# A change to a kernel

A Trainium2 kernel in Tile for eight cores. Each change is traced through the code before it is run; then its result is given, and at the end why.

## The inputs

From the reference program:

~~~python
D_MODEL = 1024
BATCH = 1
SEQ = 128
DEPTH = 2
DEC_BATCH = 1
DEC_SEQ = 512
PAST_LEN = 128
GRID_W = 64
POS_BASE = 10000.0
EPS = 1e-6
N_MOD = 9
D_FF = 2816
N_HEADS_A = 16
HEAD_DIM_A = 64
D_INNER_A = N_HEADS_A * HEAD_DIM_A
N_GROUPS_A = 2
D_STATE = 128
CONV_A = 5
SSD_CHUNK = 128
D_XBC = D_INNER_A + 2 * N_GROUPS_A * D_STATE
POOL_WINDOWS = (2, 4, 8, 16)
N_POOL_GROUPS = len(POOL_WINDOWS)
POOL_GROUP_DIM = 128
D_POOL = N_POOL_GROUPS * POOL_GROUP_DIM
D_IN_EVEN = D_INNER_A + D_XBC + 2 * N_HEADS_A + D_POOL
D_OUT_EVEN = D_INNER_A + D_POOL
N_HEADS_C = 8
MLP_CHUNK = 128
D_C = 1024
HEAD_DIM_C = D_C // N_HEADS_C
D_D = 1024
CONV_D = 31
D_IN_ODD = 2 * D_C + 2 * D_D
D_OUT_ODD = D_C + D_D
N_EVEN = (DEPTH + 1) // 2
N_ODD = DEPTH // 2
kernel_name = 'hybrid_ssd_pool_gmlp_conformer_diffusion_step'
_first_inputs = setup_float32
_narrow_inputs = setup_float32
~~~

The reference program's inputs, by name, type and shape, before any split over the cores:

~~~text
x_prompt: bfloat16 [1, 128, 1024]
x_sample: bfloat16 [1, 512, 1024]
c: bfloat16 [1, 1024]
state_ssd: bfloat16 [1, 1, 2, 16, 64, 128]
c_ctx: bfloat16 [1024]
w_mod: bfloat16 [2, 1024, 9216]
b_mod: bfloat16 [2, 9216]
norm_g: bfloat16 [2, 3, 1024]
ffn_w_gate: bfloat16 [2, 2, 1024, 2816]
ffn_w_up: bfloat16 [2, 2, 1024, 2816]
ffn_w_down: bfloat16 [2, 2, 2816, 1024]
ev_w_in: bfloat16 [1, 1024, 3104]
ev_conv_w: bfloat16 [1, 5, 1536]
ev_conv_b: bfloat16 [1, 1536]
ev_dt_bias: bfloat16 [1, 2, 16]
ev_a_log: bfloat16 [1, 2, 16]
ev_d_skip: bfloat16 [1, 16]
ev_ssd_norm_g: bfloat16 [1, 1024]
ev_pool_w: bfloat16 [1, 4, 128, 128]
ev_pool_scale: bfloat16 [1, 512]
ev_w_out: bfloat16 [1, 1536, 1024]
od_w_in: bfloat16 [1, 1024, 4096]
od_v_ln_g: bfloat16 [1, 1024]
od_v_ln_b: bfloat16 [1, 1024]
od_sp_w: bfloat16 [1, 8, 128, 128]
od_sp_b: bfloat16 [1, 8, 128]
od_dw_w: bfloat16 [1, 31, 1024]
od_dw_b: bfloat16 [1, 1024]
od_cn_g: bfloat16 [1, 1024]
od_cn_b: bfloat16 [1, 1024]
od_w_out: bfloat16 [1, 2048, 1024]
final_norm_g: bfloat16 [1024]
~~~

## The kernel

This version passes the check below. Parts that the changes do not touch are left out, as marked.

~~~python
import math
import numpy as np
import concourse.bass as bass
from concourse import mybir
BF = mybir.dt.bfloat16
F32 = mybir.dt.float32
I32 = mybir.dt.int32
ACT = mybir.ActivationFunctionType
OP = mybir.AluOpType
AX = mybir.AxisListType
ALL = ("core_a", "core_b", "hbm")
GROUPS = [list(range(8))]
D, FF, T = 1024, 2816, 640
FL = FF // 8
EPS = 1e-6
CHUNKS = (("A", 0, 384), ("B", 384, 640))
WINDOWS = (2, 4, 8, 16)
def input_shard_spec():
    return {
        "x_prompt": (None, None, ALL),
        "x_sample": (None, None, ALL),
        "c": (None, ALL),
# ... lines 23 to 42 left out
    }
def _segs(c0, c1):
    out = []
    if c0 < 128:
        out.append((0, 128 - c0, 0))
    if c1 > 128:
        out.append((max(c0, 128) - c0, c1 - c0, 1))
    return out
def _pos_table():
    q = D // 4
    freqs = np.exp(-math.log(10000.0) * np.arange(q, dtype=np.float32) / q).astype(np.float32)
    t = np.arange(512)
    ar = (t // 64).astype(np.float32)[:, None] * freqs
    ac = (t % 64).astype(np.float32)[:, None] * freqs
    pos = np.concatenate([np.sin(ar), np.cos(ar), np.sin(ac), np.cos(ac)], axis=-1)
    return np.ascontiguousarray(pos.T.astype(np.float32)).reshape(8, 128, 512)
def _band_table():
    def full(L, w):
        t = np.arange(L)
        lo = np.clip(t - w // 2, 0, L)
        hi = np.clip(t - w // 2 + w, 0, L)
        s = np.arange(L)[:, None]
        m = ((s >= lo) & (s < hi)).astype(np.float32) / (hi - lo).astype(np.float32)
        return m - np.eye(L, dtype=np.float32)
    out = np.zeros((8, 128, 6, 128), np.float32)
    for r in range(8):
# ... lines 69 to 75 left out
        out[r, :, 5] = b[256:384, 128:256]
    return out
def kernel(tc, ins, outs):
    nc = tc.nc
# ... lines 80 to 85 left out
    consts = np.stack([eye, tri, tri.T], axis=1)
    const_bf_d = nc.inline_tensor(np.ascontiguousarray(consts).astype(bf), name="const_bf")
    eye_d = nc.inline_tensor(eye, name="eye_f32")
    with (
        tc.sbuf_pool(name="per", bufs=1) as per,
# ... lines 91 to 93 left out
    ):
        V, S, P, PE = nc.vector, nc.scalar, nc.gpsimd, nc.tensor
        def mm(bufs=5):
            return ps.tile([128, 512], F32, name="mm", tag="mm", bufs=bufs)
        def ac(dt=F32, n=512):
            return ps.tile([128, n], dt, name="ac", tag="ac", bufs=3)
        last_pe = [None]
        def matmul(out, lhsT, rhs, start, stop):
            last_pe[0] = PE.matmul(out, lhsT, rhs, start=start, stop=stop)
        pending = []
        def pump(n=1):
            for _ in range(n):
                if not pending:
                    return
                inst = pending.pop(0)()
                if last_pe[0] is not None:
                    tc.add_manual_dep(
                        inst.ins,
                        last_pe[0].ins.name,
                        mybir.DependencyInfo(mybir.DependencyClass.Sync, mybir.DependencyReason.DATA),
                        reason="paced load",
                    )
        cb = per.tile([128, 3, 128], BF, name="cb")
        ident = cb[:, 0, :]
        identf = per.tile([128, 128], F32, name="identf")
        csb = per.tile([128, 2], BF, name="csb")
        nc.sync.dma_start(out=csb[:, 0:1], in_=ins["c_ctx"][:].unsqueeze(1))
        nc.sync.dma_start(out=csb[:, 1:2], in_=ins["c"][0, :].unsqueeze(1))
        wm = {}
        def load_wm(l, j0, j1):
            t = wk.tile([128, 3 * D], BF, name="wm", tag="wm", bufs=3)
            wm[(l, j0)] = t
            return nc.sync.dma_start(out=t[:], in_=ins["w_mod"][l, :, j0 * D:j1 * D])
        load_wm(0, 0, 3)
        nc.sync.dma_start(out=cb[:], in_=const_bf_d[:, :, :])
        xtok = per.tile([128, 5, 128], BF, name="xtok")
        nc.sync.dma_start(out=xtok[:, 0, :], in_=ins["x_prompt"][0])
        nc.sync.dma_start(out=xtok[:, 1:5, :], in_=ins["x_sample"][0].rearrange("(n p) d -> p n d", p=128))
        rows = per.tile([128, 128], BF, name="rows")
        V.memset(rows[:], 0.0)
        dsl = bass.ds(pid * 128, 128)
        nc.sync.dma_start(out=rows[0:6, :], in_=ins["norm_g"].rearrange("l s d -> (l s) d"))
        nc.sync.dma_start(out=rows[6:7, :], in_=ins["final_norm_g"][:].unsqueeze(0))
        nc.sync.dma_start(
            out=rows[7:25, :],
            in_=ins["b_mod"].rearrange("l (j d) -> (l j) d", d=D)[:, dsl],
        )
        pos = per.tile([128, 512], F32, name="pos")
        nc.sync.dma_start(
            out=pos[:], in_=pos_d[:, :, :].rearrange("r p t -> (r p) t")[bass.ds(pid * 128, 128), :]
        )
        grp = pid // 4
        nc.sync.dma_start(out=rows[25:30, :], in_=ins["ev_conv_w"][0][:, dsl])
        nc.sync.dma_start(out=rows[30:35, :], in_=ins["ev_conv_w"][0][:, bass.ds(grp * 128 + 1024, 128)])
        nc.sync.dma_start(out=rows[35:40, :], in_=ins["ev_conv_w"][0][:, bass.ds(grp * 128 + 1280, 128)])
        nc.sync.dma_start(out=rows[40:41, :], in_=ins["ev_conv_b"][:, dsl])
        nc.sync.dma_start(out=rows[41:42, :], in_=ins["ev_conv_b"][:, bass.ds(grp * 128 + 1024, 128)])
        nc.sync.dma_start(out=rows[42:43, :], in_=ins["ev_conv_b"][:, bass.ds(grp * 128 + 1280, 128)])
        nc.sync.dma_start(out=rows[43:44, :], in_=ins["ev_ssd_norm_g"][:, :])
        half = pid // 2
        nc.sync.dma_start(out=rows[44:45, :], in_=ins["ev_pool_scale"][:, bass.ds(half * 128, 128)])
        nc.sync.dma_start(out=rows[45:76, :], in_=ins["od_dw_w"][0])
        for i, nme in enumerate(("od_dw_b", "od_cn_g", "od_cn_b", "od_v_ln_g", "od_v_ln_b")):
            nc.sync.dma_start(out=rows[76 + i:77 + i, :], in_=ins[nme][:, :])
        nc.sync.dma_start(out=identf[:], in_=eye_d[:, :])
        ones = per.tile([128, 1], BF, name="ones")
        V.memset(ones[:], 1.0)
        wg, wu, wd = {}, {}, {}
        def decl_ffn(l, s):
            k = (l, s)
            wg[k] = per.tile([128, 8, FL], BF, name=f"wg{l}{s}", tag="wg", bufs=2)
            wu[k] = per.tile([128, 8, FL], BF, name=f"wu{l}{s}", tag="wu", bufs=2)
            wd[k] = per.tile([128, 3, D], BF, name=f"wd{l}{s}", tag="wd", bufs=2)
            def half_load(t, src, h):
                return lambda: nc.sync.dma_start(
                    out=t[:, 4 * h:4 * h + 4, :],
                    in_=src.rearrange("(k p) f -> p k f", p=128)[:, 4 * h:4 * h + 4, :],
                )
            res = []
            for h in range(2):
                res.append(half_load(wg[k], ins["ffn_w_gate"][l, s], h))
                res.append(half_load(wu[k], ins["ffn_w_up"][l, s], h))
            src = ins["ffn_w_down"][l, s]
            res.append(lambda: nc.sync.dma_start(
                out=wd[k][:, 0:2, :], in_=src[0:256, :].rearrange("(k p) f -> p k f", p=128)))
            res.append(lambda: nc.sync.dma_start(out=wd[k][0:96, 2, :], in_=src[256:352, :]))
            return res
        loads0 = decl_ffn(0, 0)
        for f in loads0[:4]:
            f()
        load_wm(0, 3, 6)
        for f in loads0[4:]:
            f()
        load_wm(0, 6, 9)
        wev = per.tile([128, 8, 4, 128], BF, name="wev", tag="wmi")
        wpd = per.tile([128, 8, 68], BF, name="wpd")
        wevo = per.tile([128, 2, D], BF, name="wevo", tag="wmo")
        evw = ins["ev_w_in"][0].rearrange("(k p) c -> p k c", p=128)
        ev_off = (pid * 128, pid * 128 + 1024, grp * 128 + 2048, grp * 128 + 2304)
        for q in range(4):
            pending.append(lambda q=q: nc.sync.dma_start(out=wev[:, :, q, :], in_=evw[:, :, bass.ds(ev_off[q], 128)]))
        pending.append(lambda: nc.sync.dma_start(out=wpd[:, :, 0:64], in_=evw[:, :, bass.ds(pid * 64 + 2592, 64)]))
        pending.append(lambda: nc.sync.dma_start(out=wpd[:, :, 64:66], in_=evw[:, :, bass.ds(pid * 2 + 2560, 2)]))
        pending.append(lambda: nc.sync.dma_start(out=wpd[:, :, 66:68], in_=evw[:, :, bass.ds(pid * 2 + 2576, 2)]))
        pending.append(lambda: nc.sync.dma_start(out=wevo[:, 0, :], in_=ins["ev_w_out"][0][bass.ds(pid * 128, 128), :]))
        pending.append(lambda: nc.sync.dma_start(
            out=wevo[:, 1, :], in_=ins["ev_w_out"][0][bass.ds(half * 128 + 1024, 128), :]))
        poolw = per.tile([64, 128], BF, name="poolw")
        pending.append(lambda: nc.sync.dma_start(
            out=poolw[:], in_=ins["ev_pool_w"][0].rearrange("g c d -> (g c) d")[bass.ds(pid * 64, 64), :]))
        band = per.tile([128, 6, 128], BF, name="band")
        pending.append(lambda: nc.sync.dma_start(
            out=band[:], in_=band_d[:, :, :, :].rearrange("r p a b -> (r p) a b")[bass.ds(pid * 128, 128), :, :]))
        dtb = per.tile([128, 4], BF, name="dtb")
        alog = per.tile([128, 4], BF, name="alog")
        pending.append(lambda: nc.sync.dma_start(
            out=dtb[:], in_=ins["ev_dt_bias"].rearrange("o d h -> (o d h)").partition_broadcast(128)))
        pending.append(lambda: nc.sync.dma_start(
            out=alog[:], in_=ins["ev_a_log"].rearrange("o d h -> (o d h)").partition_broadcast(128)))
        dsk = per.tile([128, 1], BF, name="dsk")
        for h in range(2):
            pending.append(lambda h=h: nc.sync.dma_start(
                out=dsk[64 * h:64 * h + 64, :], in_=ins["ev_d_skip"][0, h:h + 1].partition_broadcast(64)))
        h0 = per.tile([128, 2, 128], BF, name="h0")
        pending.append(lambda: nc.sync.dma_start(
            out=h0[:], in_=ins["state_ssd"][0, 0].rearrange("d h p n -> (h p) d n")))
        pending += decl_ffn(0, 1)
        for j in (0, 3, 6):
            pending.append(lambda j=j: load_wm(1, j, j + 3))
        n_before_l1 = len(pending)
        pending += decl_ffn(1, 0)
        wod = per.tile([128, 8, 4, 128], BF, name="wod", tag="wmi")
        wodo = per.tile([128, 2, D], BF, name="wodo", tag="wmo")
        odw = ins["od_w_in"][0].rearrange("(k p) c -> p k c", p=128)
        for q in range(4):
            pending.append(lambda q=q: nc.sync.dma_start(
                out=wod[:, :, q, :], in_=odw[:, :, bass.ds(pid * 128 + q * 1024, 128)]))
        for q in range(2):
            pending.append(lambda q=q: nc.sync.dma_start(
                out=wodo[:, q, :], in_=ins["od_w_out"][0][bass.ds(pid * 128 + q * 1024, 128), :]))
        spw = per.tile([128, 128], BF, name="spw")
        spb = per.tile([1, 128], BF, name="spb")
        vlb = per.tile([1, 128], BF, name="vlb")
        pending.append(lambda: nc.sync.dma_start(out=spw[:], in_=ins["od_sp_w"][0, 0]))
        pending.append(lambda: nc.sync.dma_start(out=spb[:], in_=ins["od_sp_b"][0]))
        pending.append(lambda: nc.sync.dma_start(out=vlb[:], in_=ins["od_v_ln_b"][:, :]))
        pending += decl_ffn(1, 1)
        def allgather(out, in_, pattern, stream):
            with tc.collective(replica_groups=GROUPS, shared_outs=[out], sems=1, stream=stream) as cc:
                n = cc.remote_dma_broadcast_einops(out, in_, remote_sem=cc.sems[0], repeat=pattern)
                cc.wait_inc(cc.sems[0], n, acquire=[out])
        def alltoall(out, in_, stream):
            with tc.collective(replica_groups=GROUPS, shared_outs=[out], sems=1, stream=stream) as cc:
                n = cc.remote_dma_broadcast_einops(
                    out, in_, remote_sem=cc.sems[0], rearrange="R p S f -> S p R f")
                cc.wait_inc(cc.sems[0], n, acquire=[out])
        def rsqrt(v, n, tag):
            y = wk.tile([128, n], F32, name="rs_y", tag="rs_y" + tag)
            t = wk.tile([128, n], F32, name="rs_t", tag="rs_t" + tag)
            V.tensor_scalar(t[:].bitcast(I32), v.bitcast(I32), 1, None, op0=OP.logical_shift_right)
            V.tensor_scalar(y[:].bitcast(I32), t[:].bitcast(I32), -1, 0x5F3759DF, op0=OP.mult, op1=OP.add)
            for _ in range(3):
                V.tensor_tensor(t[:], y[:], y[:], op=OP.mult)
                V.scalar_tensor_tensor(t[:], t[:], -0.5, v, op0=OP.mult, op1=OP.mult)
                V.scalar_tensor_tensor(y[:], t[:], 1.5, y[:], op0=OP.add, op1=OP.mult)
            return y
        def free_bcast(out_ps, col_of, n):
            for k in range(n):
                matmul(out_ps[:, k * 128:(k + 1) * 128], col_of(k).to_broadcast([128, 128]), identf[:], True, True)
        vec = per.tile([128, 128], F32, name="vec")
        pv = ac(BF, 1024)
        PE.transpose(pv[:, 0:128], rows[:], ident)
        V.tensor_copy(vec[:], pv[:, 0:128])
        scb = per.tile([128, 2], BF, name="scb")
        S.activation(scb[:], csb[:], ACT.Silu)
        mods = per.tile([128, 18, 2], F32, name="mods")
        aT = per.tile([128, 6, 2], F32, name="aT")
        gT = per.tile([128, 6, 2], F32, name="gT")
        shT = per.tile([128, 6, 2], BF, name="shT")
        def mod_part(l, js, stream="M"):
            nj = len(js)
            pm = ac()
            for i, j in enumerate(js):
                t = wm[(l, j - j % 3)]
                for s in range(8):
                    o = (s * nj + i) * 2
                    c0 = (j % 3) * D + s * 128
                    matmul(pm[:, o:o + 2], t[:, c0:c0 + 128], scb[:], True, True)
            mp = wk.tile([128, 8, nj * 2], F32, name="mp", tag="mp%d" % nj, bufs=1)
            mr = wk.tile([128, 8, nj * 2], F32, name="mr", tag="mr%d" % nj, bufs=1)
            V.tensor_copy(mp[:].rearrange("p a b -> p (a b)"), pm[:, 0:16 * nj])
            alltoall(mr[:], mp[:], stream)
            q0 = l * 9 + js[0]
            dst = mods[:, q0:q0 + nj, :]
            ms = wk.tile([128, nj * 2], F32, name="ms", tag="ms%d" % nj, bufs=1)
            V.tensor_reduce(ms[:], mr[:].rearrange("p r c -> p c r"), axis=AX.X, op=OP.add)
            V.tensor_tensor(
                dst, ms[:].rearrange("p (j c) -> p j c", c=2),
                vec[:, 7 + q0:7 + q0 + nj].unsqueeze(2).to_broadcast([128, nj, 2]), op=OP.add)
            for j in js:
                q, i = l * 9 + j, l * 3 + j // 3
                if j % 3 == 0:
                    V.tensor_copy(shT[:, i, :], mods[:, q, :])
                elif j % 3 == 1:
                    V.tensor_scalar(aT[:, i, :], mods[:, q, :], 1.0, vec[:, i:i + 1], op0=OP.add, op1=OP.mult)
                else:
                    V.tensor_scalar(gT[:, i, :], mods[:, q, :], 0.5 if j != 5 else 1.0, None, op0=OP.mult)
        mod_part(0, [0, 1, 2])
        xT = per.tile([128, T], F32, name="xT")
        px = ac(BF, 1024)
        for k in range(5):
            PE.transpose(px[:, k * 128:(k + 1) * 128], xtok[:, k, :], ident)
        V.tensor_copy(xT[:, 0:128], px[:, 0:128])
        V.tensor_tensor(xT[:, 128:640], px[:, 128:640], pos[:], op=OP.add)
        gathered = {}
        def send_x(i, ch):
            name, c0, c1 = ch
            W, n = c1 - c0, (c1 - c0) // 128
            sc = 2 if name == "A" else 0
            so = W + sc
            PW = so + 2 * n
            sq = wk.tile([128, W], BF, name="sq", tag="sq" + name, bufs=1)
            S.activation(sq[:], xT[:, c0:c1], ACT.Square)
            payf = xc.tile([128, PW // 2], F32, name="pay", tag="pay" + name)
            pay = payf[:].bitcast(BF)
            for a, b, cnd in _segs(c0, c1):
                V.tensor_scalar(pay[:, a:b], xT[:, c0 + a:c0 + b], aT[:, i, cnd:cnd + 1], None, op0=OP.mult)
            if sc:
                V.tensor_copy(pay[:, W:W + 2], shT[:, i, :])
            pss = ac()
            for k in range(n):
                matmul(pss[:, k:k + 1], sq[:, k * 128:(k + 1) * 128], ones[:], True, True)
            V.tensor_copy(payf[:, so // 2:so // 2 + n], pss[:, 0:n])
            xg = xc.tile([128, 8, PW // 2], F32, name="xg", tag="xg" + name)
            allgather(xg[:], payf[:], "R p f -> S p R f", name)
            gathered[name] = (xg, so)
        def norm_of(ch):
            name, c0, c1 = ch
            W, n = c1 - c0, (c1 - c0) // 128
            xg, so = gathered[name]
            v = wk.tile([128, n], F32, name="nv", tag="nv" + name)
            V.tensor_reduce(
                v[:], xg[:, :, so // 2:so // 2 + n].rearrange("p s c -> p c s"),
                axis=AX.X, op=OP.add)
            V.tensor_scalar(v[:], v[:], 1.0 / D, EPS, op0=OP.mult, op1=OP.add)
            y = rsqrt(v[:], n, name)
            pb = ac()
            free_bcast(pb, lambda k: y[:, k:k + 1], n)
            rb = wk.tile([128, W], F32, name="rb", tag="rb" + name)
            S.copy(rb[:], pb[:, 0:W])
            return xg[:].bitcast(BF), y, rb
        def proj(xg, lhs_of, M, N):
            p = mm()
            for k in range(8):
                matmul(p[0:M, 0:N], lhs_of(k), xg[:, k, 0:N], k == 0, k == 7)
            return p
        def send_y(i, ch, parts):
            name, c0, c1 = ch
            W = c1 - c0
            pt = xc.tile([128, 8, W], BF, name="pt", tag="pt" + name)
            for j in range(8):
                p = mm()
                for q, (lhs_of, rhs) in enumerate(parts):
                    matmul(p[:, 0:W], lhs_of(j), rhs, q == 0, q == len(parts) - 1)
                if j % 2:
                    V.tensor_copy(pt[:, j, :], p[:, 0:W])
                else:
                    S.copy(pt[:, j, :], p[:, 0:W])
                pump()
            rv = xc.tile([128, 8, W], BF, name="rv", tag="rv" + name)
            alltoall(rv[:], pt[:], name)
            p = ac()
            for r in range(8):
                matmul(p[:, 0:W], ident, rv[:, r, :], r == 0, r == 7)
            for a, b, cnd in _segs(c0, c1):
                V.scalar_tensor_tensor(
                    xT[:, c0 + a:c0 + b], p[:, a:b], gT[:, i, cnd:cnd + 1], xT[:, c0 + a:c0 + b],
                    op0=OP.mult, op1=OP.add)
        ffn_bias = {}
        def ffn(l, s, ch):
            name, c0, c1 = ch
            W = c1 - c0
            i = l * 3 + s * 2
            k = (l, s)
            xg, y, rb = norm_of(ch)
            N = W + (2 if name == "A" else 0)
            if name == "A":
                bias = wk.tile([128, 3, 2, 2], F32, name="fb", tag="fb")
                ffn_bias[k] = bias
            bias = ffn_bias[k]
            hs = []
            for f in range(3):
                M = 128 if f < 2 else 96
                pg = proj(xg, lambda kk: wg[k][:, kk, f * 128:f * 128 + M], M, N)
                pu = proj(xg, lambda kk: wu[k][:, kk, f * 128:f * 128 + M], M, N)
                if name == "A":
                    V.tensor_copy(bias[0:M, f, 0, :], pg[0:M, W:W + 2])
                    V.tensor_copy(bias[0:M, f, 1, :], pu[0:M, W:W + 2])
                t1 = wk.tile([128, W], BF, name="t1", tag="t1" + name)
                t2 = wk.tile([128, W], BF, name="t2", tag="t2" + name)
                V.tensor_tensor(t1[0:M, :], pg[0:M, 0:W], rb[0:M, :], op=OP.mult)
                V.tensor_tensor(t2[0:M, :], pu[0:M, 0:W], rb[0:M, :], op=OP.mult)
                sg = wk.tile([128, W], BF, name="sg", tag="sg" + name)
                h = wk.tile([128, W], BF, name="h%d" % f, tag="h%d%s" % (f, name), bufs=1)
                for a, b, cnd in _segs(c0, c1):
                    S.activation(sg[0:M, a:b], t1[0:M, a:b], ACT.Silu, bias=bias[0:M, f, 0, cnd:cnd + 1])
                    V.scalar_tensor_tensor(
                        h[0:M, a:b], t2[0:M, a:b], bias[0:M, f, 1, cnd:cnd + 1], sg[0:M, a:b],
                        op0=OP.add, op1=OP.mult)
                hs.append(h[0:M, :])
                pump(2)
            send_y(i, ch, [
                (lambda j, f=f: wd[k][0:hs[f].shape[0], f, j * 128:(j + 1) * 128], hs[f]) for f in range(3)])
        def even_mixer():
            i = 1
            diag = per.tile([128, 15, 128], BF, name="diag5")
            for q in range(15):
                P.tensor_scalar(diag[:, q, :], ident, vec[:, 25 + q:26 + q], None, op0=OP.mult)
            cin = per.tile([128, 3, 648], BF, name="cin")
            P.memset(cin[:], 0.0)
            zs = per.tile([128, T], BF, name="zs", tag="mx0")
            utok = per.tile([128, 5, 64], BF, name="utok")
            dtr = per.tile([128, 5, 4], F32, name="dtr")
            bias = per.tile([128, 4, 2], F32, name="evb")
            bpd = per.tile([128, 2, 68], F32, name="bpd")
            def cpos(t):
                return t + 2 if t < 128 else t + 6
            for ch in CHUNKS:
                name, c0, c1 = ch
                W = c1 - c0
                xg, y, rb = norm_of(ch)
                N = W + (2 if name == "A" else 0)
                for q in (1, 2, 3, 0):
# ... lines 427 to 429 left out
                    t1 = wk.tile([128, W], BF, name="t1", tag="t1" + name)
                    V.tensor_tensor(t1[:], p[:, 0:W], rb[:], op=OP.mult)
                    for a, b, cnd in _segs(c0, c1):
                        bq = bias[:, q, cnd:cnd + 1]
                        if q == 0:
                            S.activation(zs[:, c0 + a:c0 + b], t1[:, a:b], ACT.Silu, bias=bq)
                        else:
                            o = cpos(c0 + a)
                            S.activation(cin[:, q - 1, o:o + b - a], t1[:, a:b], ACT.Identity, bias=bq)
                if name == "A":
                    for cnd in range(2):
                        p = ac()
                        for k in range(8):
                            matmul(p[:, 0:68], xg[:, k, W + cnd:W + cnd + 1].to_broadcast([128, 128]),
# ... lines 444 to 446 left out
                for k2 in range(W // 128):
                    tt = c0 // 128 + k2
                    cnd = 0 if tt == 0 else 1
                    p = ac()
                    for k in range(8):
                        matmul(p[:, 0:68], xg[:, k, k2 * 128:(k2 + 1) * 128], wpd[:, k, :], k == 0, k == 7)
                    V.scalar_tensor_tensor(
                        utok[:, tt, :], p[:, 0:64], y[:, k2:k2 + 1], bpd[:, cnd, 0:64], op0=OP.mult, op1=OP.add)
                    V.scalar_tensor_tensor(
                        dtr[:, tt, :], p[:, 64:68], y[:, k2:k2 + 1], bpd[:, cnd, 64:68], op0=OP.mult, op1=OP.add)
                pump(3)
            xbc = per.tile([128, 3, T], BF, name="xbc")
            for g in (1, 2, 0):
                for t0, t1_ in ((0, 128), (128, 640)):
                    p = mm()
                    L = t1_ - t0
# ... lines 463 to 467 left out
            pooled = per.tile([64, T], BF, name="pooled")
# ... lines 469 to 483 left out
            yp = per.tile([128, T], BF, name="yp", tag="mx4")
# ... lines 485 to 488 left out
            aneg = per.tile([128, 4], F32, name="aneg")
            S.activation(aneg[:], alog[:], ACT.Exp)
            V.tensor_scalar(aneg[:], aneg[:], -1.0, None, op0=OP.mult)
            dt = per.tile([128, 5, 4], F32, name="dt")
            e = per.tile([128, 5, 4], F32, name="dte")
# ... lines 494 to 498 left out
            av = per.tile([128, 5, 4], F32, name="av")
            V.tensor_tensor(av[:], dt[:], aneg[:].unsqueeze(1).to_broadcast([128, 5, 4]), op=OP.mult)
            ah = per.tile([128, 5, 4], BF, name="ah")
            al = per.tile([128, 5, 4], BF, name="al")
# ... lines 503 to 508 left out
            nacs = per.tile([128, 5, 4], F32, name="nacs")
# ... lines 510 to 516 left out
            H = {}
            hf = wk.tile([128, 128], BF, name="Hst", tag="Hst", bufs=8)
            hb = wk.tile([128, 128], BF, name="Hst", tag="Hst", bufs=8)
# ... lines 520 to 522 left out
            st_out = per.tile([128, 2, 128], BF, name="st_out")
            sall = per.tile([128, 8, 2, 128], BF, name="sall")
            M_, CE, xds, sts, decE = {}, {}, {}, {}, {}
            for tt in range(5):
# ... lines 527 to 530 left out
                btok = wk.tile([128, 128], BF, name="btok", tag="btok")
# ... lines 532 to 538 left out
                dec = wk.tile([128, 4], F32, name="dec", tag="dec")
                dE = wk.tile([128, 4], F32, name="dE", tag="dE", bufs=5)
# ... lines 541 to 549 left out
                seg = wk.tile([128, 4, 128], F32, name="seg", tag="seg", bufs=1)
# ... lines 551 to 553 left out
                lm = wk.tile([128, 4, 128], BF, name="lm", tag="lm")
                S.activation(lm[:], seg[:], ACT.Exp)
                if tt > 0:
                    Eb = wk.tile([128, 4, 128], BF, name="Eb", tag="Eb")
                    S.activation(Eb[:].rearrange("p j t -> p (j t)"), pb[:], ACT.Exp)
                    ce = wk.tile([128, 4, 128], BF, name="ce", tag="ce", bufs=4)
# ... lines 560 to 563 left out
                sm = wk.tile([128, 2, 128], BF, name="sm", tag="sm")
                V.tensor_tensor(sm[:], psc[:, 0:128].unsqueeze(1).to_broadcast([128, 2, 128]), cb[:, 1:3, :], op=OP.mult)
                Mt = wk.tile([128, 4, 128], BF, name="Mt", tag="Mt", bufs=5)
# ... lines 567 to 570 left out
                xd = wk.tile([128, 4, 64], BF, name="xd", tag="xd", bufs=5)
                xdd = wk.tile([128, 4, 64], BF, name="xdd", tag="xdd")
# ... lines 573 to 585 left out
                else:
                    matmul(pst[:, 0:256], btok[:], xdd[:].rearrange("p j c -> p (j c)"), True, True)
                    sv = wk.tile([128, 4, 64], F32, name="sv", tag="sv", bufs=4)
# ... lines 589 to 597 left out
            for tt in (1, 2, 3):
                nh = wk.tile([128, 128], BF, name="Hst", tag="Hst", bufs=8)
# ... lines 600 to 604 left out
            for tt in (4, 3, 2):
                nh = wk.tile([128, 128], BF, name="Hst", tag="Hst", bufs=8)
# ... lines 607 to 611 left out
            yz = per.tile([128, T], BF, name="yz", tag="mx1")
            ysq = per.tile([128, T], BF, name="ysq", tag="mx2")
            pss = ac()
            for tt in range(5):
                tk = slice(tt * 128, (tt + 1) * 128)
                py = mm()
                for h in range(2):
                    ops = []
                    for d in range(2):
                        j = 2 * d + h
                        ops.append((xds[tt][:, j, :], M_[tt][:, j, :]))
                        if tt > 0:
                            ops.append((H[(d, tt)][:, h * 64:(h + 1) * 64], CE[tt][:, j, :]))
                    for q, (l_, r_) in enumerate(ops):
                        matmul(py[64 * h:64 * h + 64, 0:128], l_, r_, q == 0, q == len(ops) - 1)
                yf = wk.tile([128, 128], F32, name="yf", tag="yf")
                V.scalar_tensor_tensor(yf[:], xbc[:, 0, tk], dskf[:], py[:, 0:128], op0=OP.mult, op1=OP.add)
# ... lines 629 to 631 left out
            sp = per.tile([128, 5], F32, name="evsp")
            sr = per.tile([128, 8, 5], F32, name="evsr")
            V.tensor_copy(sp[:], pss[:, 0:5])
            allgather(sr[:], sp[:], "R p f -> S p R f", "M")
            v = per.tile([128, 5], F32, name="evv")
# ... lines 637 to 639 left out
            yn = per.tile([128, T], BF, name="yn", tag="mx3")
            for ch in CHUNKS:
                name, c0, c1 = ch
                pb = ac()
                free_bcast(pb, lambda k: y[:, c0 // 128 + k:c0 // 128 + k + 1], (c1 - c0) // 128)
                V.scalar_tensor_tensor(yn[:, c0:c1], yz[:, c0:c1], vec[:, 43:44], pb[:, 0:c1 - c0],
                                       op0=OP.mult, op1=OP.mult)
                send_y(i, ch, [
# ... lines 648 to 651 left out
        def odd_mixer():
            i = 4
            dw = per.tile([128, 31], F32, name="dwh")
            V.tensor_scalar(dw[:], vec[:, 45:76], 0.5, None, op0=OP.mult)
            diag = per.tile([128, 31, 128], BF, name="diag31")
            for q in range(31):
                P.tensor_scalar(diag[:, q, :], ident, dw[:, q:q + 1], None, op0=OP.mult)
            cin = per.tile([128, 700], BF, name="cin2")
            P.memset(cin[:], 0.0)
            ug = per.tile([128, T], BF, name="ug", tag="mx0")
            vg = per.tile([128, T], BF, name="vg", tag="mx1")
            bias = per.tile([128, 4, 2], F32, name="odb")
            bh = per.tile([128, 2], F32, name="odbh")
            pw = ac(BF, 1024)
            PE.transpose(pw[:, 0:128], spw[:], ident)
            spT = per.tile([128, 128], BF, name="spT")
            V.tensor_copy(spT[:], pw[:, 0:128])
            prs = ac()
            matmul(prs[0:1, 0:128], ones[:], spT[:], True, True)
            rsb = per.tile([1, 2, 128], BF, name="rsb")
            V.tensor_copy(rsb[:, 0, :], prs[0:1, 0:128])
            V.tensor_tensor(rsb[:, 1, :], prs[0:1, 0:128], rsb[:, 0, :], op=OP.subtract)
            one_row = per.tile([1, 128], BF, name="one_row")
            V.memset(one_row[:], 1.0)
            pbt = ac()
            matmul(pbt[:, 0:128], vlb[:], rsb[:, 0, :], True, False)
            matmul(pbt[:, 0:128], vlb[:], rsb[:, 1, :], False, False)
            matmul(pbt[:, 0:128], one_row[:], spb[:], False, True)
            BT = per.tile([128, 128], F32, name="BT")
            V.tensor_copy(BT[:], pbt[:, 0:128])
            def cpos(t):
                return t + 15 if t < 128 else t + 45
            vT, vstat = {}, {}
            for ch in CHUNKS:
# ... lines 686 to 688 left out
                N = W + (2 if name == "A" else 0)
                gat = wk.tile([128, W], BF, name="gat", tag="gat" + name, bufs=1)
                tht = wk.tile([128, W], BF, name="tht", tag="tht" + name, bufs=1)
                for q in (1, 2, 3, 0):
# ... lines 693 to 697 left out
                    t1 = wk.tile([128, W], BF, name="t1", tag="t1" + name)
                    V.tensor_tensor(t1[:], p[:, 0:W], rb[:], op=OP.mult)
                    for a, b, cnd in _segs(c0, c1):
                        bq = bias[:, q, cnd:cnd + 1]
                        if q < 2:
                            dst = ug if q == 0 else vg
                            S.activation(dst[:, c0 + a:c0 + b], t1[:, a:b], ACT.Gelu_apprx_tanh, bias=bq)
                        elif q == 2:
                            S.activation(gat[:, a:b], t1[:, a:b], ACT.Identity, bias=bq)
                        else:
                            S.activation(tht[:, a:b], t1[:, a:b], ACT.Tanh, bias=bh[:, cnd:cnd + 1], scale=0.5)
                            o = cpos(c0 + a)
                            V.scalar_tensor_tensor(cin[:, o:o + b - a], tht[:, a:b], 1.0, gat[:, a:b],
                                                   op0=OP.add, op1=OP.mult)
                    if q == 1:
                        vsq = wk.tile([128, W], BF, name="vsq", tag="vsq" + name, bufs=1)
# ... lines 714 to 718 left out
                        vs = wk.tile([128, 2 * n], F32, name="vs", tag="vs" + name, bufs=1)
                        V.tensor_copy(vs[:], pst[:, 0:2 * n])
                        vr = wk.tile([128, 8, 2 * n], F32, name="vr", tag="vr" + name, bufs=1)
# ... lines 722 to 725 left out
                        vt = wk.tile([128, n, 128], BF, name="vt", tag="vt" + name, bufs=1)
# ... lines 727 to 729 left out
            def ln_stats(stat, n, tag):
                s = wk.tile([128, n, 2], F32, name="ln_s", tag="ln_s" + tag)
                V.tensor_reduce(s[:].rearrange("p n c -> p (n c)"), stat.rearrange("p r c -> p c r"), axis=AX.X, op=OP.add)
                V.tensor_scalar(s[:], s[:], 1.0 / D, None, op0=OP.mult)
                v = wk.tile([128, n], F32, name="ln_v", tag="ln_v" + tag)
                V.tensor_tensor(v[:], s[:, :, 0], s[:, :, 0], op=OP.mult)
                V.tensor_tensor(v[:], s[:, :, 1], v[:], op=OP.subtract)
                V.tensor_scalar(v[:], v[:], 0.0, EPS, op0=OP.max, op1=OP.add)
                y = rsqrt(v[:], n, tag)
                nm = wk.tile([128, n], F32, name="ln_m", tag="ln_m" + tag)
                V.scalar_tensor_tensor(nm[:], s[:, :, 0], -1.0, y[:], op0=OP.mult, op1=OP.mult)
                return y, nm
            y2 = per.tile([128, T], BF, name="y2")
            y2q = per.tile([128, T], BF, name="y2q", tag="mx2")
            yd = per.tile([128, T], BF, name="yd", tag="mx3")
            yc = per.tile([128, T], BF, name="yc", tag="mx4")
            cr = {}
            for ch in CHUNKS:
# ... lines 748 to 762 left out
                cs = wk.tile([128, 2 * n], F32, name="cs", tag="cs" + name, bufs=1)
                V.tensor_copy(cs[:], pst[:, 0:2 * n])
                c_r = wk.tile([128, 8, 2 * n], F32, name="cr", tag="cr" + name, bufs=1)
                allgather(c_r[:], cs[:], "R p f -> S p R f", name)
                cr[name] = c_r
            for ch in CHUNKS:
# ... lines 769 to 771 left out
                vn = wk.tile([128, n, 128], BF, name="vn", tag="vn" + name, bufs=1)
# ... lines 773 to 777 left out
                tv = wk.tile([128, n, 128], F32, name="tv", tag="tv" + name, bufs=1)
# ... lines 779 to 782 left out
            for ch in CHUNKS:
# ... lines 784 to 789 left out
                tn = wk.tile([128, W], F32, name="tn", tag="tn" + name, bufs=1)
                V.tensor_tensor(tn[:], pr[:, 0:W], y2[:, c0:c1], op=OP.mult)
                V.tensor_tensor(tn[:], pn[:, 0:W], tn[:], op=OP.add)
                S.activation(yd[:, c0:c1], tn[:], ACT.Silu, bias=vec[:, 78:79], scale=vec[:, 77:78])
                send_y(i, ch, [
                    (lambda j: wodo[:, 0, j * 128:(j + 1) * 128], yc[:, c0:c1]),
# ... lines 796 to 798 left out
        def finish(ch):
            name, c0, c1 = ch
            W, n = c1 - c0, (c1 - c0) // 128
            sq = wk.tile([128, W], BF, name="sq", tag="sq" + name, bufs=1)
            S.activation(sq[:], xT[:, c0:c1], ACT.Square)
            xf = wk.tile([128, W], BF, name="xf", tag="xf" + name, bufs=1)
            V.tensor_scalar(xf[:], xT[:, c0:c1], vec[:, 6:7], None, op0=OP.mult)
            payf = xc.tile([128, W // 2 + n], F32, name="payf", tag="pay" + name)
            pay = payf[:].bitcast(BF)
            pt = ac(BF, 1024)
            for k in range(n):
                PE.transpose(pt[:, k * 128:(k + 1) * 128], xf[:, k * 128:(k + 1) * 128], ident)
            V.tensor_copy(pay[:, 0:W], pt[:, 0:W])
            pss = ac()
            for k in range(n):
                matmul(pss[:, k:k + 1], sq[:, k * 128:(k + 1) * 128], ones[:], True, True)
            V.tensor_copy(payf[:, W // 2:W // 2 + n], pss[:, 0:n])
            xg = xc.tile([128, 8, W // 2 + n], F32, name="xgf", tag="xg" + name)
            allgather(xg[:], payf[:], "R p f -> S p R f", name)
            v = wk.tile([128, n], F32, name="nv", tag="nv" + name)
            V.tensor_reduce(v[:], xg[:, :, W // 2:W // 2 + n].rearrange("p s c -> p c s"),
                            axis=AX.X, op=OP.add)
            V.tensor_scalar(v[:], v[:], 1.0 / D, EPS, op0=OP.mult, op1=OP.add)
            y = rsqrt(v[:], n, name)
            ob = xc.tile([128, n, 8, 128], BF, name="ob", tag="pt" + name)
            for k in range(n):
                src = xg[:].bitcast(BF)[:, :, k * 128:(k + 1) * 128]
                if k % 2:
                    S.activation(ob[:, k], src, ACT.Copy, scale=y[:, k:k + 1])
                else:
                    V.tensor_scalar(ob[:, k], src, y[:, k:k + 1], None, op0=OP.mult)
                tt = c0 // 128 + k
                dst = outs[0][0] if tt == 0 else outs[1][0, (tt - 1) * 128:tt * 128, :]
                nc.sync.dma_start(out=dst, in_=ob[:, k].rearrange("p r d -> p (r d)"))
        dskf = per.tile([128, 1], F32, name="dskf")
        for ch in CHUNKS:
            send_x(0, ch)
        for ch in CHUNKS:
            ffn(0, 0, ch)
            if ch[0] == "A":
                mod_part(0, [3, 4, 5, 6, 7, 8])
            send_x(1, ch)
        V.tensor_copy(dskf[:], dsk[:])
        even_mixer()
        for ch in CHUNKS:
            ffn(0, 1, ch)
            if ch[0] == "A":
                mod_part(1, list(range(9)))
            send_x(3, ch)
        for ch in CHUNKS:
            ffn(1, 0, ch)
            send_x(4, ch)
        odd_mixer()
        for ch in CHUNKS:
            ffn(1, 1, ch)
            finish(ch)
        assert not pending, len(pending)
~~~

## The check

Each version is built for the chip and then run in the instruction-level simulator with its race detector on. The run must end, and the outputs must be finite and agree with the reference within bounds. A version can fail by a data race, a semaphore race, a deadlock, NaN or inf, wrong values, a read of memory that it has not written, or a refusal by the build. The simulator fills memory that was never written with NaN and refuses most reads of bytes that still belong to an earlier tile. Tile gives a tile its slot at its first write; tiles of one tag take their slots in the order in which the code first writes them, while other ready work may be reordered; a deadlock over slots is found when the kernel is built.

## Change 1, to the kernel above

~~~diff
--- before.py
+++ after.py
@@ -118,46 +118,50 @@
         identf = per.tile([128, 128], F32, name="identf")
         csb = per.tile([128, 2], BF, name="csb")
         nc.sync.dma_start(out=csb[:, 0:1], in_=ins["c_ctx"][:].unsqueeze(1))
-        nc.sync.dma_start(out=csb[:, 1:2], in_=ins["c"][0, :].unsqueeze(1))
+        nc.scalar.dma_start(out=csb[:, 1:2], in_=ins["c"][0, :].unsqueeze(1))
         wm = {}
         def load_wm(l, j0, j1):
             t = wk.tile([128, 3 * D], BF, name="wm", tag="wm", bufs=3)
             wm[(l, j0)] = t
             return nc.sync.dma_start(out=t[:], in_=ins["w_mod"][l, :, j0 * D:j1 * D])
         load_wm(0, 0, 3)
-        nc.sync.dma_start(out=cb[:], in_=const_bf_d[:, :, :])
-        xtok = per.tile([128, 5, 128], BF, name="xtok")
-        nc.sync.dma_start(out=xtok[:, 0, :], in_=ins["x_prompt"][0])
-        nc.sync.dma_start(out=xtok[:, 1:5, :], in_=ins["x_sample"][0].rearrange("(n p) d -> p n d", p=128))
-        rows = per.tile([128, 128], BF, name="rows")
+        rows = per.tile([32, 128], BF, name="rows")
+        rows2 = per.tile([64, 128], BF, name="rows2")
         V.memset(rows[:], 0.0)
+        V.memset(rows2[:], 0.0)
         dsl = bass.ds(pid * 128, 128)
-        nc.sync.dma_start(out=rows[0:6, :], in_=ins["norm_g"].rearrange("l s d -> (l s) d"))
-        nc.sync.dma_start(out=rows[6:7, :], in_=ins["final_norm_g"][:].unsqueeze(0))
+        nc.scalar.dma_start(out=cb[:], in_=const_bf_d[:, :, :])
+        nc.scalar.dma_start(out=rows[0:6, :], in_=ins["norm_g"].rearrange("l s d -> (l s) d"))
+        nc.scalar.dma_start(out=rows[6:7, :], in_=ins["final_norm_g"][:].unsqueeze(0))
         nc.sync.dma_start(
             out=rows[7:25, :],
             in_=ins["b_mod"].rearrange("l (j d) -> (l j) d", d=D)[:, dsl],
         )
+        xtok = per.tile([128, 5, 128], BF, name="xtok")
+        nc.scalar.dma_start(out=xtok[:, 0, :], in_=ins["x_prompt"][0])
+        nc.scalar.dma_start(out=xtok[:, 1:5, :], in_=ins["x_sample"][0].rearrange("(n p) d -> p n d", p=128))
         pos = per.tile([128, 512], F32, name="pos")
         nc.sync.dma_start(
             out=pos[:], in_=pos_d[:, :, :].rearrange("r p t -> (r p) t")[bass.ds(pid * 128, 128), :]
         )
+        nc.scalar.dma_start(out=identf[:], in_=eye_d[:, :])
         grp = pid // 4
-        nc.sync.dma_start(out=rows[25:30, :], in_=ins["ev_conv_w"][0][:, dsl])
-        nc.sync.dma_start(out=rows[30:35, :], in_=ins["ev_conv_w"][0][:, bass.ds(grp * 128 + 1024, 128)])
-        nc.sync.dma_start(out=rows[35:40, :], in_=ins["ev_conv_w"][0][:, bass.ds(grp * 128 + 1280, 128)])
-        nc.sync.dma_start(out=rows[40:41, :], in_=ins["ev_conv_b"][:, dsl])
-        nc.sync.dma_start(out=rows[41:42, :], in_=ins["ev_conv_b"][:, bass.ds(grp * 128 + 1024, 128)])
-        nc.sync.dma_start(out=rows[42:43, :], in_=ins["ev_conv_b"][:, bass.ds(grp * 128 + 1280, 128)])
-        nc.sync.dma_start(out=rows[43:44, :], in_=ins["ev_ssd_norm_g"][:, :])
         half = pid // 2
-        nc.sync.dma_start(out=rows[44:45, :], in_=ins["ev_pool_scale"][:, bass.ds(half * 128, 128)])
-        nc.sync.dma_start(out=rows[45:76, :], in_=ins["od_dw_w"][0])
-        for i, nme in enumerate(("od_dw_b", "od_cn_g", "od_cn_b", "od_v_ln_g", "od_v_ln_b")):
-            nc.sync.dma_start(out=rows[76 + i:77 + i, :], in_=ins[nme][:, :])
-        nc.sync.dma_start(out=identf[:], in_=eye_d[:, :])
         ones = per.tile([128, 1], BF, name="ones")
         V.memset(ones[:], 1.0)
+        def late_rows():
+            q = nc.sync
+            q.dma_start(out=rows2[0:5, :], in_=ins["ev_conv_w"][0][:, dsl])
+            q.dma_start(out=rows2[5:10, :], in_=ins["ev_conv_w"][0][:, bass.ds(grp * 128 + 1024, 128)])
+            q.dma_start(out=rows2[10:15, :], in_=ins["ev_conv_w"][0][:, bass.ds(grp * 128 + 1280, 128)])
+            q.dma_start(out=rows2[15:16, :], in_=ins["ev_conv_b"][:, dsl])
+            q.dma_start(out=rows2[16:17, :], in_=ins["ev_conv_b"][:, bass.ds(grp * 128 + 1024, 128)])
+            q.dma_start(out=rows2[17:18, :], in_=ins["ev_conv_b"][:, bass.ds(grp * 128 + 1280, 128)])
+            q.dma_start(out=rows2[18:19, :], in_=ins["ev_ssd_norm_g"][:, :])
+            q.dma_start(out=rows2[19:20, :], in_=ins["ev_pool_scale"][:, bass.ds(half * 128, 128)])
+            q.dma_start(out=rows2[20:51, :], in_=ins["od_dw_w"][0])
+            for i, nme in enumerate(("od_dw_b", "od_cn_g", "od_cn_b", "od_v_ln_g", "od_v_ln_b")):
+                q.dma_start(out=rows2[51 + i:52 + i, :], in_=ins[nme][:, :])
         wg, wu, wd = {}, {}, {}
         def decl_ffn(l, s):
             k = (l, s)
@@ -181,10 +185,10 @@
         loads0 = decl_ffn(0, 0)
         for f in loads0[:4]:
             f()
-        load_wm(0, 3, 6)
-        for f in loads0[4:]:
-            f()
-        load_wm(0, 6, 9)
+        pending.append(loads0[4])
+        pending.append(loads0[5])
+        pending.append(lambda: load_wm(0, 3, 6))
+        pending.append(lambda: load_wm(0, 6, 9))
         wev = per.tile([128, 8, 4, 128], BF, name="wev", tag="wmi")
         wpd = per.tile([128, 8, 68], BF, name="wpd")
         wevo = per.tile([128, 2, D], BF, name="wevo", tag="wmo")
@@ -252,7 +256,7 @@
             t = wk.tile([128, n], F32, name="rs_t", tag="rs_t" + tag)
             V.tensor_scalar(t[:].bitcast(I32), v.bitcast(I32), 1, None, op0=OP.logical_shift_right)
             V.tensor_scalar(y[:].bitcast(I32), t[:].bitcast(I32), -1, 0x5F3759DF, op0=OP.mult, op1=OP.add)
-            for _ in range(3):
+            for _ in range(2):
                 V.tensor_tensor(t[:], y[:], y[:], op=OP.mult)
                 V.scalar_tensor_tensor(t[:], t[:], -0.5, v, op0=OP.mult, op1=OP.mult)
                 V.scalar_tensor_tensor(y[:], t[:], 1.5, y[:], op0=OP.add, op1=OP.mult)
@@ -262,8 +266,12 @@
                 matmul(out_ps[:, k * 128:(k + 1) * 128], col_of(k).to_broadcast([128, 128]), identf[:], True, True)
         vec = per.tile([128, 128], F32, name="vec")
         pv = ac(BF, 1024)
-        PE.transpose(pv[:, 0:128], rows[:], ident)
-        V.tensor_copy(vec[:], pv[:, 0:128])
+        PE.transpose(pv[:, 0:32], rows[:], ident[0:32, 0:32])
+        V.tensor_copy(vec[:, 0:25], pv[:, 0:25])
+        def late_vec():
+            pv = ac(BF, 1024)
+            PE.transpose(pv[:, 0:64], rows2[:], ident[0:64, 0:64])
+            V.tensor_copy(vec[:, 25:81], pv[:, 0:56])
         scb = per.tile([128, 2], BF, name="scb")
         S.activation(scb[:], csb[:], ACT.Silu)
         mods = per.tile([128, 18, 2], F32, name="mods")
@@ -327,7 +335,11 @@
             xg = xc.tile([128, 8, PW // 2], F32, name="xg", tag="xg" + name)
             allgather(xg[:], payf[:], "R p f -> S p R f", name)
             gathered[name] = (xg, so)
+            normed[name] = compute_norm(ch)
+        normed = {}
         def norm_of(ch):
+            return normed[ch[0]]
+        def compute_norm(ch):
             name, c0, c1 = ch
             W, n = c1 - c0, (c1 - c0) // 128
             xg, so = gathered[name]
@@ -359,7 +371,6 @@
                     V.tensor_copy(pt[:, j, :], p[:, 0:W])
                 else:
                     S.copy(pt[:, j, :], p[:, 0:W])
-                pump()
             rv = xc.tile([128, 8, W], BF, name="rv", tag="rv" + name)
             alltoall(rv[:], pt[:], name)
             p = ac()
@@ -401,14 +412,14 @@
                         h[0:M, a:b], t2[0:M, a:b], bias[0:M, f, 1, cnd:cnd + 1], sg[0:M, a:b],
                         op0=OP.add, op1=OP.mult)
                 hs.append(h[0:M, :])
-                pump(2)
+                pump(3 if name == "A" else 1)
             send_y(i, ch, [
                 (lambda j, f=f: wd[k][0:hs[f].shape[0], f, j * 128:(j + 1) * 128], hs[f]) for f in range(3)])
         def even_mixer():
             i = 1
             diag = per.tile([128, 15, 128], BF, name="diag5")
             for q in range(15):
-                P.tensor_scalar(diag[:, q, :], ident, vec[:, 25 + q:26 + q], None, op0=OP.mult)
+                S.activation(diag[:, q, :], ident, ACT.Copy, scale=vec[:, 25 + q:26 + q])
             cin = per.tile([128, 3, 648], BF, name="cin")
             P.memset(cin[:], 0.0)
             zs = per.tile([128, T], BF, name="zs", tag="mx0")
@@ -655,7 +666,7 @@
             V.tensor_scalar(dw[:], vec[:, 45:76], 0.5, None, op0=OP.mult)
             diag = per.tile([128, 31, 128], BF, name="diag31")
             for q in range(31):
-                P.tensor_scalar(diag[:, q, :], ident, dw[:, q:q + 1], None, op0=OP.mult)
+                S.activation(diag[:, q, :], ident, ACT.Copy, scale=dw[:, q:q + 1])
             cin = per.tile([128, 700], BF, name="cin2")
             P.memset(cin[:], 0.0)
             ug = per.tile([128, T], BF, name="ug", tag="mx0")
@@ -833,9 +844,12 @@
         dskf = per.tile([128, 1], F32, name="dskf")
         for ch in CHUNKS:
             send_x(0, ch)
+        pump(4)
         for ch in CHUNKS:
             ffn(0, 0, ch)
             if ch[0] == "A":
+                late_rows()
+                late_vec()
                 mod_part(0, [3, 4, 5, 6, 7, 8])
             send_x(1, ch)
         V.tensor_copy(dskf[:], dsk[:])
~~~

### Trace

1. The diff, in order.
- `csb[:, 1:2]`, `cb`, `xtok`, some `rows` loads and `identf` move from `nc.sync` to `nc.scalar`.
- `rows` shrinks to [32, 128]. A new `rows2` [64, 128] gets a memset, and `late_rows()` fills it.
- `loads0[4]`, `loads0[5]` and two `load_wm` calls go from direct issue to the head of `pending`.
- `rsqrt` runs two iterations instead of three.
- `vec` is filled in two parts: columns 0:25, then 25:81 in `late_vec()` (PSUM tag "ac").
- `send_x` now ends with `compute_norm`; `norm_of` becomes a lookup in `normed`.
- `pump()` leaves the `send_y` loop. In `ffn`, `pump(2)` becomes 3 for chunk A and 1 for chunk B.
- The `diag` builds move from `P.tensor_scalar` to `S.activation(..., ACT.Copy, scale=...)`.
- `pump(4)` is added before the first `ffn`; `late_rows()` and `late_vec()` are called after `ffn(0, 0, A)`.

2. Scalar-queue loads. Are these legal, and ordered with their readers? The Trainium skill's DMA page makes plain, same-dtype copies issued from SP or ACT hardware-generated, and these are plain. Every destination is a tile, so the readers (`PE.transpose` of `xtok`, the `identf` matmul) get semaphore waits on the actual DMA. In program order each load precedes its reader: `cb` before the transposes, `identf` before `free_bcast`. Closed.

3. Rows and columns of `vec`. `rows` holds 6 + 1 + 18 = 25 rows, 0..24, and the memset covers 25..31. The transpose takes [32, 128] against `ident[0:32, 0:32]` and writes 32 bf16 columns from column 0, an even and aligned run. For `rows2`, row 0 maps to column 25, row 15 to 40, row 18 to 43, row 19 to 44, rows 20..50 to 45..75 and rows 51..55 to 76..80. That makes 56 columns, and `pv[:, 0:56]` goes to `vec[:, 25:81]`. These match the uses `vec[:, 43:44]`, `vec[:, 45:76]` and `vec[:, 77:79]`.
   Is a column of 25 or above read before `late_vec`? `mod_part(0, ...)` reads `7 + q0` up to at most column 15, `aT` reads 0..5, and `send_x` reads none. The first read is the `diag` loop in `even_mixer`, after `late_vec`. Closed.

4. `rsqrt` with two steps. The seed constant gives a few percent of error at worst, and Newton steps square it: about 2e-3, then about 5e-6. Beside bf16 payloads that is small. Closed.

5. `compute_norm` moved. Does `normed` exist when called? It is assigned before the first `send_x` call. `gathered[name]` is set on the line before. `nv`, `rs_y` and `rb` carry per-chunk tags, and the next `send_x` of the same chunk comes after that chunk's last reader in program order. `ffn(0, 0, A)` uses the A entry, then `send_x(1, A)` replaces it while B keeps its own. `pb` takes one "ac" slot and is read at once by `S.copy`. Closed.

6. `diag` on ScalarE. The input `ident` is SBUF bf16, and the scale is an F32 [128, 1] column of `vec` or `dw`. The skill's ScalarE page allows a per-partition pointer scale. The values equal those of the multiply. Closed.

7. The contents of `pending`, numbered.
- 0, 1: `loads0[4]`, `loads0[5]`
- 2, 3: `load_wm(0, 3, 6)`, `load_wm(0, 6, 9)`
- 4..7: `wev`
- 8..10: `wpd`
- 11, 12: `wevo`
- 13: `poolw`
- 14: `band`
- 15: `dtb`
- 16: `alog`
- 17, 18: `dsk`, two halves
- 19: `h0`
- 20..25: `decl_ffn(0, 1)`
- 26..28: `load_wm(1, ...)`
- 29..34: `decl_ffn(1, 0)`
- 35..38: `wod`
- 39, 40: `wodo`
- 41..43: `spw`, `spb`, `vlb`
- 44..49: `decl_ffn(1, 1)`

   The total is 50.

8. Does every load get issued ahead of its first reader in the code? Since `pump` calls the closure, a load does not exist for the tracer until it is popped.
- `pump(4)` pops 0..3. `wd[(0, 0)]` and both `wm` tiles are therefore written before `send_y` and `mod_part(0, [3, ..., 8])`. The lookups `wm[(0, 3)]` and `wm[(0, 6)]` exist. Closed.
- `ffn(0, 0, A)`: three trips of `pump(3)` pop 4..12, so 13 are issued.
- `ffn(0, 0, B)`: three trips of `pump(1)` pop 13, 14 and 15, so 16 are issued.
- `send_y` pops nothing now; `send_x`, `mod_part`, `late_rows` and `late_vec` contain no `pump`.

   The next statement is `V.tensor_copy(dskf[:], dsk[:])`. The only writers of `dsk` are items 17 and 18, and only 0..15 have been popped. The read therefore stands in the code before any write.

9. Was this different before? Formerly each `ffn` chunk popped 3 × 2 + 8 = 14, so 28 over both chunks, and `dsk` stood at 13 and 14 of the old list. The removed `pump()` in `send_y` is what had placed it early enough.

10. Could the framework order the late load ahead of the copy? Dependencies come from access history: a write issued later is ordered after an earlier read, as a write-after-read. The copy therefore has no producer to wait for, and `dskf` takes whatever lies at `dsk`, bytes never written. No other line writes `dsk`, so no schedule repairs it.

11. The remaining deadlines. The printed `pump(3)` in `even_mixer` runs for two chunks and pops 16..21, so 22 are issued unless a left-out line pumps. `alog` and `h0` are then written within the mixer's first loop. `ffn(0, 1, A)` at f = 0 reads `wg[k][:, kk, ...]` for kk 0..7, but items 22 and 23 (second halves of `wg` and `wu`) come with the first `pump(3)`, after those matmuls. On the printed lines that is a second read of unwritten memory, met later.
    The final assertion: 4 + 12 + 6 + 12 + 12 + 12 = 58 calls against 50 items, so the list empties. Closed.

12. Weighing. The first fault is the `dskf` copy reading `dsk` with no prior write: it is certain, and it rests on fully printed lines. The `wg`/`wu` second halves follow. Being refused by the builder, or a slot cycle because the tile has no slot at its read, is a lesser alternative; NaN carried onward would come only after the read itself. The forecast is a read of memory never written.

Verdict before the run: it reads memory that it has not written, or goes out of bounds (chance of passing: 3 in 100).

### Result

The version read memory that it had not written, or went out of bounds.

~~~text
concourse.bass_interp.WorkerFailure: Worker process crashed during simulation: 1 (exit code 1), 2 (exit code 1), 3 (exit code 1), 4 (exit code 1), 5 (exit code 1), 6 (exit code 1), 7 (exit code 1), 8 (exit code 1)
Worker 1 raised RuntimeError: Attempt to read data for sbuf tensor dsk_145 (id: 25) accessed memory that's uninitialized
(The other workers' errors are in this exception's `raised`, and on stderr.)
~~~

## Trying a fix

Step 8 found this fault: dsk_145 in worker 1's message is the tile `dsk`, whose writers, items 17 and 18, sit behind the 16 loads popped. Three more pops must precede the `dskf` copy; placed there, they also bring forward items 22 and 23 of step 11.

~~~diff
--- before.py
+++ after.py
@@ -853,4 +853,5 @@
                 mod_part(0, [3, 4, 5, 6, 7, 8])
             send_x(1, ch)
+        pump(3)
         V.tensor_copy(dskf[:], dsk[:])
         even_mixer()
~~~

Items 16 to 18 now precede the copy. The mixer's two pumps reach item 24; `ffn(0, 1, A)` pops 25 before `send_y` reads it and reaches 33; chunk B reaches 36, and `ffn(1, 0)` reaches 48. Item 49 comes before its `send_y`. Slots reused by these loads have had their earlier readers by then. No space is added. Left-out lines, and a fault hidden in the moved norm or the late rows, remain the risk. Chance of passing: 83 in 100.

The patched version passed the check.

The run confirms that three pops before the copy suffice for `dsk` and that nothing left over fails the check; the patched version was not run on a chip. It cures the fault and keeps the whole change, giving up only the later place in the code of the loads behind item 15. Moving the `dskf` copy behind the mixer's first `pump(3)` is another place. Counts past the mixer assume that left-out lines do not pump.

## Why change 1 failed

The deciding rule comes from the code and from the check's own terms: a load exists only once `pump` pops its closure, the closures of items 17 and 18 are the only writers of `dsk`, and unwritten bytes may as a rule not be read.

In the original kernel two `ffn` chunks popped 28, past `dsk` at 13 and 14.

A chip would be harmed: by the code's order the copy takes whatever SBUF holds, and `dskf` scales the skip term of `yf`.

The trace in hindsight. Step 8 decided it, and step 9's count of 28 against 13 and 14 also holds. The message bears out step 10's answer that a later load cannot serve the copy, and rules out step 12's alternative of a build refusal. Step 11's second fault, the second halves of `wg` and `wu` for `ffn(0, 1, A)`, was not run by itself; it rests on the printed `pump(3)` alone, since lines of `even_mixer` are left out. The patched version does not have it: on the printed lines the 19 pops before the copy and the mixer's 6 issue through item 24 before that `ffn`. Item 25, the last part of `wd`, follows in its first `pump(3)`, ahead of `send_y`.

On the printed lines step 11 missed a further fault of the same kind. On the printed lines 22 + 12 + 12 = 46 loads are issued before `ffn(1, 1, A)`, items 0 to 45, while its first matmuls also read items 46 and 47, the second halves of `wg` and `wu` for `(1, 1)`. With the three added pops `ffn(1, 0)` ends at item 48, so the patched version does not have this fault either. It was not run by itself, and left-out lines of either mixer that pump would change the count.

To carry over. When loads are deferred in a queue of closures and a change alters the number of pops or adds entries at the head, count the pops before each first reader against the position of its load; an assertion that the queue ends empty does not show this.
